# A change to a kernel

A Trainium2 kernel in raw Bass. Each change is traced through the code before it is run; then its result is given, and at the end why.

## The inputs

From the reference program:

~~~python
D_MODEL = 1024
BATCH = 1
SEQ = 512
DEPTH = 1
DEC_BATCH = 1
DEC_SEQ = 32
PAST_LEN = 256
CHUNK = 64
SSM_EXPAND = 2
D_INNER = SSM_EXPAND * D_MODEL
SSM_HEAD_DIM = 64
SSM_HEADS = D_INNER // SSM_HEAD_DIM
SSM_GROUPS = 8
SSM_HPG = SSM_HEADS // SSM_GROUPS
D_STATE = 128
SSM_CONV = 4
CONV_DIM = D_INNER + 2 * SSM_GROUPS * D_STATE
HEAD_DIM = 64
N_HEADS = D_MODEL // HEAD_DIM
N_KV_HEADS = 4
Q_PER_KV = N_HEADS // N_KV_HEADS
WINDOW = 128
PREV_CHUNKS = WINDOW // CHUNK
ROT_DIM = HEAD_DIM // 4
ROPE_THETA = 500000.0
D_FF = ((8 * D_MODEL // 3 + 255) // 256) * 256
FFN_CONV = 3
NORM_EPS = 1e-6
_IN_WIDTHS = (D_INNER, CONV_DIM, SSM_HEADS, N_HEADS * HEAD_DIM, N_KV_HEADS * HEAD_DIM, N_KV_HEADS * HEAD_DIM, 2 * D_MODEL)
IN_SPLITS = tuple(sum(_IN_WIDTHS[:i + 1]) for i in range(len(_IN_WIDTHS) - 1))
IN_WIDTH = sum(_IN_WIDTHS)
kernel_name = 'hybrid_ssd_swa_sink_convffn_stream_step'
~~~

The reference program's inputs, by name, type and shape:

~~~text
x_prompt: float32 [1, 512, 1024]
x_sample: float32 [1, 32, 1024]
cache_k: float32 [1, 1, 128, 4, 64]
cache_v: float32 [1, 1, 128, 4, 64]
state_ssm: float32 [1, 1, 32, 64, 128]
state_conv: float32 [1, 1, 3, 4096]
state_ffn_conv: float32 [1, 1, 2, 2816]
c_prompt: float32 [1, 1024]
c_sample: float32 [1, 1024]
w_ada: float32 [1, 1024, 6144]
b_ada: float32 [1, 6144]
norm_mix_pre: float32 [1, 1024]
norm_mix_post: float32 [1, 1024]
w_in: float32 [1, 1024, 9760]
ssm_conv_w: float32 [1, 4, 4096]
ssm_conv_b: float32 [1, 4096]
ssm_dt_bias: float32 [1, 32]
ssm_a_log: float32 [1, 32]
ssm_d: float32 [1, 32]
ssm_norm: float32 [1, 2048]
attn_sinks: float32 [1, 16]
w_ssm_out: float32 [1, 2048, 1024]
w_att_out: float32 [1, 1024, 1024]
w_out: float32 [1, 1024, 1024]
norm_ffn_pre: float32 [1, 1024]
norm_ffn_post: float32 [1, 1024]
w_ffn_in: float32 [1, 1024, 5632]
ffn_conv_w: float32 [1, 3, 2816]
ffn_conv_b: float32 [1, 2816]
w_ffn_out: float32 [1, 2816, 1024]
~~~

## The kernel

This version passes the check below. Parts that the changes do not touch are left out, as marked.

~~~python
from contextlib import ExitStack
import concourse.bass as bass
import numpy as np
from concourse import mybir
F32 = mybir.dt.float32
F32R = mybir.dt.float32r
ALU = mybir.AluOpType
ACT = mybir.ActivationFunctionType
AX = mybir.AxisListType
P = 128
D = 1024
KB = D // P
T, S = 512, 32
# ... lines 14 to 16 left out
HW = TW // 2
LEAD = 4
GROUPS, HPG, HD, NS = 8, 4, 64, 128
# ... lines 20 to 28 left out
RAW_SLOTS, HL_SLOTS = 3, 2
Y_SLOTS = 4
# ... lines 31 to 36 left out
def halves(ap):
    return ap.rearrange("p (a b) -> p a b", a=2)
# ... lines 39 to 42 left out
def build_layer(nc, i, o, scratch):
# ... lines 44 to 46 left out
    def sems(stack, names):
        return [stack.enter_context(nc.semaphore(n)) for n in names.split()]
    with top:
        psum = top.enter_context(nc.psum_tensor("psum", [P, 8, 512], F32))
# ... lines 51 to 53 left out
        eps_c, one_c = consts[:, 0:1], consts[:, 1:2]
# ... lines 55 to 64 left out
        hp_hi = sb(top, "hp_hi", [P, KB, TW], F32R)
        hp_lo = sb(top, "hp_lo", [P, KB, TW], F32R)
        def slot(s):
            return psum[:, 2 * s:2 * s + 2, 0:HW]
# ... lines 69 to 83 left out
            def load(self, sp, n):
                if not self.raw_ready <= n < len(self.src):
                    return
                if n - RAW_SLOTS >= self.hl_ready:
                    sp.wait_ge(self.lo_done, n - RAW_SLOTS - self.hl_ready + 1)
                sp.dma_start(raw_w[self.raw_slot(n)][:], self.src[n]).then_inc(self.landed[self.raw_slot(n)], 16)
# ... lines 90 to 106 left out
            def split_lo(self, eng, n):
                if not self.splits(n):
                    return
                eng.wait_ge(self.hi_done, n - self.hl_ready + 1)
                eng.tensor_tensor(flat(w_lo[self.hl_slot(n)]), raw_w[self.raw_slot(n)][:],
                                  flat(w_hi[self.hl_slot(n)]).bitcast(F32), ALU.subtract).then_inc(self.lo_done, 1)
# ... lines 113 to 141 left out
            def link(eng, ins):
                count[0] += 1
                ins.then_inc(sem, 1)
                eng.wait_ge(sem, count[0])
# ... lines 146 to 292 left out
        with ExitStack() as loop_st:
# ... lines 294 to 720 left out
            mrg = sb(mrg_st, "mrg", [P, KB, TW], side="right")
            with ExitStack() as st:
# ... lines 723 to 899 left out
                def scan_output(dve, g, c):
# ... lines 901 to 904 left out
                    for t in range(2):
                        ins = dve.scalar_tensor_tensor(out=y[:, t, c0:c0 + L], in0=cv[:, 2 + t, c0:c0 + L],
# ... lines 907 to 909 left out
                def scan_state(dve, g, c):
# ... lines 911 to 916 left out
                    for r in range(HPG):
                        ins = dve.scalar_tensor_tensor(out=h_[:, r, :], in0=h_[:, r, :], scalar=e_b[:, r, c0 + L - 1:c0 + L],
# ... lines 919 to 925 left out
                def dve_group(dve, g, link):
                    at.turn_no = g
                    def taps(t, ks):
                        if ks[0] == 1:
                            dve.wait_ge(tap_s, 4 * g + t + 1)
                        for k in ks:
                            ins = dve.scalar_tensor_tensor(
# ... lines 933 to 1064 left out
                def scan(pe, g, c):
# ... lines 1066 to 1077 left out
                    for r in range(HPG):
                        half, t = r % 2, r // 2
# ... lines 1080 to 1160 left out
                with nc.Block(no_gpsimd_drain=True) as block:
# ... lines 1162 to 1194 left out
                    def _(dve):
                        link = chain(dve_s)
# ... lines 1197 to 1205 left out
            att.close()
            hq_st = ExitStack()
# ... lines 1208 to 1224 stand in the diff
                    [i["w_ffn_out"][n] for n in range(FT)])
# ... lines 1226 to 1242 stand in the diff
                act.activation(halves(dst[:]), slot(bank_slot), ACT.Sqrt, bias=eps_c, scale=scale).then_inc(sem, 1)
            with ExitStack() as ms:
                wide_hi = sb(ms, "y_hi", [P, 16, TW], F32R)
                wide_lo = sb(ms, "y_lo", [P, 16, TW], F32R)
                rs = sb(ms, "y_rstd", [P, 2, TW])
                sq = sb(ms, "ysq", [P, 2, TW])
# ... lines 1249 to 1304 stand in the diff
                    def _(pool):
                        def y_lo(g):
                            for t in range(2):
                                pool.wait_ge(yhi_s, 2 * g + t + 1)
                                pool.tensor_tensor(wide_lo[:, 2 * g + t, :], yl[g % Y_SLOTS][:, t, :],
                                                   wide_hi[:, 2 * g + t, :].bitcast(F32), ALU.subtract).then_inc(ylo_s, 1)
# ... lines 1311 to 1326 stand in the diff
                        def square(g):
                            act.wait_ge(in_y[g % Y_SLOTS], 16 * (g // Y_SLOTS + 1))
                            if g >= 1:
                                act.wait_ge(add_s, g)
# ... lines 1331 to 1341 stand in the diff
                                act.wait_ge(yn_s, 2 * g + t + 1)
                                act.activation(wide_hi[:, 2 * g + t, :], yl[g % Y_SLOTS][:, t, :], ACT.Copy).then_inc(yhi_s, 1)
                        def att_hi(t):
                            act.wait_ge(in_att[AL_BUF[t]], 16 * AL_BUF[0:t + 1].count(AL_BUF[t]))
# ... lines 1346 to 1392 stand in the diff
                        def add_squares(g):
                            dve.wait_ge(sq_s, g + 1)
                            if g >= 2:
                                dve.wait_ge(ss_s, g - 1)
                            dve.tensor_tensor(sq_sum[g % 2][:], sq[:, 0, :], sq[:, 1, :], ALU.add).then_inc(add_s, 1)
                        def gated(m):
                            if m == KB - 1:
                                dve.wait_ge(ev_s, 1)
                            dve.wait_ge(w.used, A0 + m + 1)
                            dve.scalar_tensor_tensor(out=halves(mrg[:, m, :]), in0=halves(mrg[:, m, :]), scalar=1.0, in1=att_slot(m),
                                                     op0=ALU.add, op1=ALU.mult).then_inc(m_s, 1)
                        def att_lo(t):
                            dve.wait_ge(ahi_s, t + 1)
# ... lines 1406 to 1438 stand in the diff
                            dve.wait_ge(mhi_s, t + 1)
# ... lines 1440 to 1451 stand in the diff
                        merged_lo(KB - 1)
                        dve.wait_ge(mlo_s, KB)
                    @block.tensor
                    def _(pe):
                        def tile(s, hi, lo, sums=None, at=None):
                            for k in range(KB):
                                w.multiply(pe, slot(s), hi[:, k, :], lo[:, k, :], k == 0, k == KB - 1)
                                if k == at:
                                    sum_squares(sums)
# ... lines 1461 to 1467 stand in the diff
                            mm.then_inc(ss_s, 1)
                        tile(0, hp_hi, hp_lo)
# ... lines 1470 to 1486 stand in the diff
                            elif m >= 2:
                                pe.wait_ge(m_s, KB + m - 1)
                            for k in range(16):
# ... lines 1490 to 1500 stand in the diff
                            w.half(pe, psum[:, 0, 0:HW], O0, k, hp_hi, hp_lo, 0, w.used)
                        for k in range(KB):
                            w.half(pe, psum[:, 2, 0:HW], O0 + 1, k, hp_hi, hp_lo, 0, w.used)
# ... lines 1504 to 1506 left out
            with ExitStack() as ms:
# ... lines 1508 to 1510 left out
                rs = sb(ms, "ors", [P, TW])
# ... lines 1512 to 1514 left out
                def half_of(t, h):
                    return t[:, h * HW:(h + 1) * HW]
                sqo = [half_of(th, n) for n in range(2)]
                sqx = [half_of(sqx_all[n // 2], n % 2) for n in range(4)]
# ... lines 1519 to 1524 stand in the diff
                in_ada = sems(ms, " ".join(f"o_ada{n}" for n in range(4)))
                row_done, row_s, turn_s = sems(ms, "o_rowdone o_row o_turn")
                ROW_BANK = (5, 7, 1, 3)
                with nc.Block(no_gpsimd_drain=True) as block:
                    @block.sync
                    def _(sp):
                        def load_ada(p):
                            if p >= 4:
                                sp.wait_ge(row_done, p // 2 - 1)
                            sp.dma_start(ada[p % 4][:], i["w_ada"][SCALE2 + p // 2][:, KB // 2 * (p % 2):KB // 2 * (p % 2 + 1), :]).then_inc(
                                in_ada[p % 4], 16)
                        def load_x(c):
                            h, t = divmod(c, KB)
# ... lines 1538 to 1560 stand in the diff
                            load_ada(p)
                        for n in range(5, 7):
# ... lines 1563 to 1568 left out
                    def _(pool):
                        def h_lo(c):
                            h, t = divmod(c, KB)
                            pool.wait_ge(hhi_s, c + 1)
                            pool.tensor_tensor(half_of(hq_lo[:, t, :], h), tmp[c % 3][:, 0:HW], half_of(hq_hi[:, t, :], h).bitcast(F32),
# ... lines 1574 to 1600 stand in the diff
                            act.wait_ge(oss_s, h + 1)
                            root_of(O_BANK[h], h)
# ... lines 1603 to 1605 left out
                        def square(c):
# ... lines 1607 to 1610 left out
                            act.activation(sqx[c % 4], half_of(mrg[:, t, :], h), ACT.Square).then_inc(sqx_s, 1)
                        def row(a):
                            act.wait_ge(row_done, a + 1)
                            if a >= 2:
                                act.wait_ge(turn_s, 1)
                            act.activation(mod_row[:, a % 2, :], psum[:, ROW_BANK[a], :], ACT.Copy).then_inc(row_s, 1)
                        def h_hi(c):
# ... lines 1618 to 1660 stand in the diff
                            square(c)
                        row(2)
# ... lines 1663 to 1666 left out
                        for c in range(8, 16):
                            h_hi(c)
# ... lines 1669 to 1681 stand in the diff
                        def residual(c):
                            h, t = divmod(c, KB)
# ... lines 1684 to 1686 left out
                            for c0, L, g in HALF_RANGES[h]:
                                ins = dve.scalar_tensor_tensor(out=mrg[:, t, c0:c0 + L], in0=mrg[:, t, c0:c0 + L],
# ... lines 1689 to 1691 left out
                        def modulated(c):
# ... lines 1693 to 1696 left out
                            link(dve, dve.tensor_tensor(b[:, 0:HW], half_of(mrg[:, t, :], h), psum[:, X_BANK[h], 0:HW], ALU.mult))
                            for c0, L, g in HALF_RANGES[h]:
# ... lines 1699 to 1715 stand in the diff
                                                           in1=bcast_mid(vecs[:, 2, :], 2), op0=ALU.add, op1=ALU.mult))
# ... lines 1717 to 1733 stand in the diff
                        reciprocal(4, X_BANK[1], 1)
                        for c in range(8, 16):
                            modulated(c)
                    @block.tensor
                    def _(pe):
# ... lines 1739 to 1745 stand in the diff
                            pe.wait_ge(sqx_s, c + 1)
                            sums(X_BANK[h], sqx[c % 4], t == 0, t == KB - 1).then_inc(ssx_s, 1)
                        def row_steps(p):
                            a = p // 2
                            pe.wait_ge(in_ada[p % 4], 16 * (p // 4 + 1))
                            for k in range(KB // 2 * (p % 2), KB // 2 * (p % 2 + 1)):
                                q = k % QUADS
                                mm = pe.matmul(psum[CW * q:CW * (q + 1), ROW_BANK[a], :], c_silu[:, k, :], ada[p % 4][:, k % 4, :],
# ... lines 1754 to 1789 stand in the diff
                        for n in range(4):
                            for k in range(KB):
                                if n == 0:
                                    pe.wait_ge(hlo_s, k + 1)
                                w.half(pe, psum[:, ffn_bank(n), 0:HW], F0 + n, k, hq_hi, hq_lo, 0)
# ... lines 1795 to 1801 stand in the diff
                                x_squares(9)
                            elif n == 2:
# ... lines 1804 to 1815 left out
            tile_s, = sems(st, "z_tile")
            wide_hi = sb(st, "wide_hi", [P, FT - KB, TW], F32R)
            wide_lo = sb(st, "wide_lo", [P, FT - KB, TW], F32R)
            with ExitStack() as ms:
# ... lines 1820 to 1823 left out
                (in_s, fe_s, fcv_s, fth_s, fsl_s, ff_s, fhi_s, flo_s, fst_s, dve_s, z_s, o_s) = sems(
# ... lines 1825 to 1833 left out
                with nc.Block(no_gpsimd_drain=True) as block:
# ... lines 1835 to 1854 left out
                    def _(act):
                        act.wait_ge(z_s, 2)
                        def round_hi(f):
                            act.wait_ge(ff_s, f + 1)
                            act.activation(wide(f, 0), sl[f % 2][:], ACT.Copy).then_inc(fhi_s, 1)
                        for n in range(2 * FT):
                            split_ahead(w.split_hi, act, n)
                            f, up = divmod(n, 2)
                            if not up:
                                act.wait_ge(w.used, F0 + n + 1)
# ... lines 1865 to 1877 left out
                    def _(dve):
                        link = chain(dve_s)
# ... lines 1880 to 1921 left out
            with ExitStack() as ms:
                sq = [sb(ms, f"zsq{n}", [P, TW]) for n in range(2)]
                rs0 = sb(ms, "zrs", [P, TW])
                ev_s, sq_s, ss_s, root_s, y_s, dve_s, o_s = sems(ms, "z_ev z_sq z_ss z_root z_y z_dve z_o")
# ... lines 1926 to 1930 left out
                LAST = KB - 1
                with nc.Block(no_gpsimd_drain=True) as block:
# ... lines 1933 to 1954 left out
                    def _(act):
# ... lines 1956 to 1970 left out
                        for p, (c0, L, bank, sbank) in enumerate(PARTS):
                            act.wait_ge(part_s, p + 1)
                            act.activation(sq[1][:, c0:c0 + L], psum[:, bank, 0:L], ACT.Square).then_inc(sq7_s, 1)
                            for g, (a, b) in enumerate(((c0, min(c0 + L, S0)), (S0, c0 + L))):
                                if a < b:
                                    ins = act.activation(fo[:, LAST, a:b], psum[:, bank, a - c0:b - c0], ACT.Identity, bias=0.0,
                                                         scale=gate[:, 1, LAST, g:g + 1])
# ... lines 1978 to 1981 left out
                    def _(dve):
                        link = chain(dve_s)
                        def gated(t):
                            for c0, L, g in RANGES:
                                ins = dve.tensor_scalar(fo[:, t, c0:c0 + L], fo[:, t, c0:c0 + L], gate[:, 1, t, g:g + 1], None, ALU.mult)
                            ins.then_inc(gated_s, 1)
# ... lines 1988 to 2069 left out
    w_att = chunks(a["w_att_out"][0])
# ... lines 2071 to 2087 left out
    half, theta = 8, 500000.0
# ... lines 2089 to 2146 left out
~~~

## The check

Each version is built for the chip and then run in the instruction-level simulator with its race detector on. The run must end, and the outputs must be finite and agree with the reference within bounds. A version can fail by a data race, a semaphore race, a deadlock, NaN or inf, wrong values, a read of memory that it has not written, or a refusal by the build. The simulator fills memory that was never written with NaN and refuses most reads of bytes that still belong to an earlier tile.

## Change 1, to the kernel above

~~~diff
--- before.py
+++ after.py
@@ -1208,17 +1208,18 @@
             hq_hi = sb(hq_st, "hq_hi", [P, KB, TW], F32R, side="right")
             hq_lo = sb(hq_st, "hq_lo", [P, KB, TW], F32R, side="right")
         with ExitStack() as st:
-            G1, A0 = 0, 3
+            G1, A0 = 0, 4
             N1 = A0 + KB
-            src = [i["w_gate"][8 + KB - 1], i["w_gate"][0], i["w_gate"][1]] + [i["w_att"][m] for m in range(KB)]
+            AHEAD = 3
+            src = [i["w_gate"][8 + KB - 1]] + [i["w_gate"][m] for m in range(AHEAD)] + [i["w_att"][m] for m in range(KB)]
             for m in range(KB):
                 src += [i["w_ssm"][2 * m], i["w_ssm"][2 * m + 1]]
-                if m + 2 < KB:
-                    src.append(i["w_gate"][m + 2])
+                if m + AHEAD < KB:
+                    src.append(i["w_gate"][m + AHEAD])
             def after_ssm(m):
-                return N1 + (3 * m if m < KB - 1 else 3 * m - 1) + 2
+                return N1 + 2 * (m + 1) + min(m, KB - AHEAD)
             def att_slot(m):
-                return slot((m + 1) % 2)
+                return slot(m % 2)
             O0 = len(src)
             F0, Z0, END = O0 + KB, O0 + KB + 2 * FT, O0 + KB + 3 * FT
             src += ([i["w_out"][n] for n in range(KB)] + [i["w_ffn_in"][n] for n in range(2 * FT)] +
@@ -1226,17 +1227,17 @@
             w = Stream(st, "m", src, NCH + GROUPS * GT + 1, True, [])
             free_s, = sems(st, "o_free")
             first, second = w.hl_slot(O0), w.hl_slot(O0 + 1)
-            SECOND_PASS = (2, 3, 4, 5, 0, 1, 6, 7)
-            w.plan.update({O0: first, O0 + 1: second, O0 + 6: 2, O0 + 7: 3})
-            for n in range(4):
-                w.plan[O0 + 2 + n] = w.plan[F0 + n] = 4 + n
+            w.plan.update({O0 + n: (first, second, 4, 5, 6, 7, 2, 3)[n] for n in range(KB)})
+            w.plan.update({F0 + n: (first, second, 4, 5)[n] for n in range(4)})
             for n in range(F0 + 4, END):
-                w.plan[n] = (first, second, 2, 3)[(n - F0) % 4]
+                w.plan[n] = (2, 3, first, second)[(n - F0) % 4]
                 w.wait_free[n] = (w.used, n - 3)
             for n in range(2, KB):
                 w.wait_free[O0 + n] = (None, 0)
-            for n in range(KB):
-                w.wait_free[F0 + n] = (free_s, n + 1)
+            for n, tile in enumerate((0, 1, 2, 3, 6, 7)):
+                w.wait_free[F0 + n] = (free_s, tile + 1)
+            w.wait_free[F0 + 6] = (w.used, F0 + 1)
+            w.wait_free[F0 + 7] = (w.used, F0 + 2)
             tmp = [sb(st, f"tmp{n}", [P, TW]) for n in range(3)]
             th = sb(st, "th", [P, TW])
             def root(act, dst, sem, scale, bank_slot):
@@ -1249,56 +1250,53 @@
                 yl = [sb(ms, f"yl{n}", [P, 2, TW]) for n in range(Y_SLOTS)]
                 sq_sum = tmp[0:2]
                 al0 = sb(ms, "al0", [P, TW])
-                AL_BUF = (0, 1, 2, 3, 0, 1, 2, 0)
-                al_bufs = (al0[:], yl[Y_SLOTS - 1][:, 0, :], yl[Y_SLOTS - 1][:, 1, :], rs[:, 1, :])
+                AL_BUF = (0, 1, 2, 3, 4, 5, 2, 3)
+                al_bufs = (th[:], tmp[2][:], rs[:, 1, :], al0[:], yl[Y_SLOTS - 1][:, 0, :], yl[Y_SLOTS - 1][:, 1, :])
                 al = [al_bufs[b] for b in AL_BUF]
-                ths = [th, tmp[2]]
-                ATT_DVE = (0, 1, 2, 3, 6, 7)
+                ths = [th[:], tmp[2][:], rs[:, 1, :]]
+                ATT_DVE = 4
                 snorm = sb(ms, "snorm", [P, 16])
                 (in_c, yn_s, yhi_s, ylo_s, th_s, m_s, dve_s, ahi_s, alo_s, alo_pool, ev_s, sq_s, add_s, ss_s, root_s, rec_s,
                  mhi_s, mlo_s) = sems(
                     ms, "m_c m_yn m_yhi m_ylo m_th m_m m_dve m_ahi m_alo m_alop m_ev m_sq m_add m_ss m_root m_rec m_mhi m_mlo")
-                in_att = sems(ms, " ".join(f"m_att{n}" for n in range(4)))
+                in_att = sems(ms, " ".join(f"m_att{n}" for n in range(6)))
                 in_y = sems(ms, " ".join(f"m_y{n}" for n in range(Y_SLOTS)))
                 def sum_slot(g):
                     return slot(3 - g % 2)
                 def wait_att_lo(eng, t):
-                    if t in ATT_DVE:
-                        eng.wait_ge(alo_s, ATT_DVE.index(t) + 1)
+                    if t < ATT_DVE:
+                        eng.wait_ge(alo_s, t + 1)
                     else:
-                        eng.wait_ge(alo_pool, t - 3)
+                        eng.wait_ge(alo_pool, t + 1 - ATT_DVE)
                 with nc.Block(no_gpsimd_drain=True) as block:
                     @block.sync
                     def _(sp):
                         def load_y(g):
                             sp.dma_start(flat(yl[g % Y_SLOTS]), scratch["y"][g * P:(g + 1) * P, :]).then_inc(in_y[g % Y_SLOTS], 16)
                         def load_att(t):
-                            if t >= 4:
+                            if t >= 6:
                                 wait_att_lo(sp, max(n for n in range(t) if AL_BUF[n] == AL_BUF[t]))
                             sp.dma_start(al[t], scratch["att"][:, t, :]).then_inc(in_att[AL_BUF[t]], 16)
+                        load_att(0)
                         load_y(0)
-                        load_att(0)
+                        load_att(1)
                         load_y(1)
-                        load_att(1)
-                        load_att(2)
-                        load_att(3)
+                        w.load(sp, RAW_SLOTS)
+                        for t in range(2, 6):
+                            load_att(t)
                         sp.dma_start(snorm[:], i["ssm_norm"]).then_inc(in_c, 16)
-                        load_att(4)
-                        w.load(sp, RAW_SLOTS)
+                        w.load(sp, RAW_SLOTS + 1)
                         load_y(2)
-                        load_att(5)
                         load_att(6)
-                        w.load(sp, RAW_SLOTS + 1)
                         load_att(7)
                         w.load(sp, RAW_SLOTS + 2)
                         wait_att_lo(sp, 5)
-                        wait_att_lo(sp, 6)
                         load_y(3)
                         w.load(sp, RAW_SLOTS + 3)
                         for g in range(Y_SLOTS, GROUPS):
-                            w.load(sp, RAW_SLOTS + g)
                             sp.wait_ge(ylo_s, 2 * (g - Y_SLOTS + 1))
                             load_y(g)
+                            w.load(sp, RAW_SLOTS + g)
                         for n in range(RAW_SLOTS + GROUPS, O0 + RAW_SLOTS):
                             w.load(sp, n)
                     @block.gpsimd
@@ -1311,16 +1309,20 @@
                         def att_lo(t):
                             pool.wait_ge(ahi_s, t + 1)
                             pool.tensor_tensor(hq_lo[:, t, :], al[t], hq_hi[:, t, :].bitcast(F32), ALU.subtract).then_inc(alo_pool, 1)
-                        for n in range(A0 + 1):
+                        for n in range(A0):
                             w.split_lo(pool, n)
                         att_lo(4)
                         att_lo(5)
+                        w.split_lo(pool, A0)
+                        att_lo(6)
                         w.split_lo(pool, A0 + 1)
-                        for m in range(GROUPS + 1):
-                            w.split_lo(pool, A0 + m + 2)
-                            if m >= 1:
-                                y_lo(m - 1)
-                        for n in range(A0 + GROUPS + 3, O0 + HL_SLOTS):
+                        att_lo(7)
+                        y_lo(0)
+                        y_lo(1)
+                        for m in range(2, GROUPS):
+                            w.split_lo(pool, A0 + m)
+                            y_lo(m)
+                        for n in range(A0 + GROUPS, O0 + HL_SLOTS):
                             w.split_lo(pool, n)
                     @block.scalar
                     def _(act):
@@ -1331,11 +1333,9 @@
                             act.activation(sq[:], yl[g % Y_SLOTS][:], ACT.Square).then_inc(sq_s, 1)
                         def y_root(g):
                             act.wait_ge(ss_s, g + 1)
-                            if g == 1:
-                                wait_att_lo(act, 3)
-                            elif g >= 2:
-                                act.wait_ge(yn_s, 2 * (g - 1))
-                            act.activation(halves(rs[:, g % 2, :]), sum_slot(g), ACT.Sqrt, bias=eps_c,
+                            if g >= 1:
+                                act.wait_ge(rec_s, g)
+                            act.activation(halves(rs[:, 0, :]), sum_slot(g), ACT.Sqrt, bias=eps_c,
                                            scale=1.0 / (2 * P)).then_inc(root_s, 1)
                         def y_hi(g):
                             for t in range(2):
@@ -1346,47 +1346,59 @@
                             act.activation(hq_hi[:, t, :], al[t], ACT.Copy).then_inc(ahi_s, 1)
                         def gate_tanh(m, n, src):
                             act.wait_ge(w.used, n + 1)
-                            if m >= 2:
-                                act.wait_ge(m_s, KB + m - 1)
-                            act.activation(halves(ths[m % 2][:]), src, ACT.Tanh, scale=0.5).then_inc(th_s, 1)
+                            if m < AHEAD:
+                                wait_att_lo(act, (0, 1, 6)[m])
+                            else:
+                                act.wait_ge(m_s, KB + m - AHEAD + 1)
+                            act.activation(halves(ths[m % AHEAD]), src, ACT.Tanh, scale=0.5).then_inc(th_s, 1)
                         w.split_hi(act, 1)
+                        att_hi(0)
                         square(0)
-                        att_hi(0)
                         act.wait_ge(w.used, G1 + 1)
                         act.activation(halves(mrg[:, KB - 1, :]), slot(0), ACT.Tanh, scale=0.5).then_inc(ev_s, 1)
                         w.split_hi(act, 2)
+                        att_hi(1)
                         y_root(0)
                         square(1)
-                        for t in range(1, 4):
-                            att_hi(t)
-                        w.split_hi(act, A0)
-                        gate_tanh(0, 1, slot(1))
+                        att_hi(2)
+                        att_hi(3)
+                        w.split_hi(act, 3)
                         att_hi(4)
                         att_hi(5)
-                        w.split_hi(act, A0 + 1)
+                        y_root(1)
+                        gate_tanh(0, 1, slot(1))
+                        w.split_hi(act, A0)
                         gate_tanh(1, 2, slot(0))
                         att_hi(6)
+                        y_hi(0)
+                        square(2)
+                        w.split_hi(act, A0 + 1)
                         att_hi(7)
-                        y_root(1)
-                        square(2)
-                        for m in range(GROUPS + 1):
-                            if m >= 1:
-                                y_hi(m - 1)
-                            if m < GROUPS:
-                                w.split_hi(act, A0 + m + 2)
+                        gate_tanh(2, 3, slot(1))
+                        y_root(2)
+                        y_hi(1)
+                        square(3)
+                        for m in range(GROUPS):
+                            if m + 3 < GROUPS:
+                                y_root(m + 3)
+                            w.split_hi(act, A0 + m + 2)
                             if m + 2 < GROUPS:
-                                y_root(m + 2)
-                            if m + 3 < GROUPS:
-                                square(m + 3)
-                        for n in range(21):
-                            w.split_hi(act, N1 + n + 2)
-                            if n % 3 == 2 and n < 18:
-                                gate_tanh(n // 3 + 2, N1 + n, slot(2))
-                        for t in range(KB):
-                            if t == KB - 1:
-                                w.split_hi(act, O0 + 1)
+                                y_hi(m + 2)
+                            if m + 4 < GROUPS:
+                                square(m + 4)
+                        def merged_hi(t):
                             act.wait_ge(m_s, KB + t + 1)
                             act.activation(hp_hi[:, t, :], mrg[:, t, :], ACT.Copy, scale=0.5).then_inc(mhi_s, 1)
+                        for n in range(20):
+                            if n in (17, 18, 19):
+                                for t in range(2 * (n - 17), 2 * (n - 16)):
+                                    merged_hi(t)
+                            w.split_hi(act, N1 + n + 2)
+                            if n % 3 == 2 and n < 15:
+                                gate_tanh(n // 3 + AHEAD, N1 + n, slot(2))
+                        merged_hi(6)
+                        w.split_hi(act, O0 + 1)
+                        merged_hi(7)
                     @block.vector
                     def _(dve):
                         link = chain(dve_s)
@@ -1406,33 +1418,29 @@
                             dve.tensor_tensor(hq_lo[:, t, :], al[t], hq_hi[:, t, :].bitcast(F32), ALU.subtract).then_inc(alo_s, 1)
                         def y_reciprocal(g):
                             dve.wait_ge(root_s, g + 1)
-                            dve.reciprocal(rs[:, g % 2, :], rs[:, g % 2, :]).then_inc(rec_s, 1)
+                            dve.reciprocal(sum_slot(g), halves(rs[:, 0, :])).then_inc(rec_s, 1)
                         def y_norm(g):
                             dve.wait_ge(rec_s, g + 1)
                             for t in range(2):
                                 y = yl[g % Y_SLOTS][:, t, :]
-                                dve.scalar_tensor_tensor(out=y, in0=y, scalar=snorm[:, 2 * g + t:2 * g + t + 1], in1=rs[:, g % 2, :],
-                                                         op0=ALU.mult, op1=ALU.mult).then_inc(yn_s, 1)
+                                dve.scalar_tensor_tensor(out=halves(y), in0=halves(y), scalar=snorm[:, 2 * g + t:2 * g + t + 1],
+                                                         in1=sum_slot(g), op0=ALU.mult, op1=ALU.mult).then_inc(yn_s, 1)
+                        att_lo(0)
                         add_squares(0)
-                        att_lo(0)
+                        att_lo(1)
                         y_reciprocal(0)
                         add_squares(1)
-                        for t in range(1, 4):
-                            att_lo(t)
+                        att_lo(2)
+                        att_lo(3)
                         dve.wait_ge(in_c, 16)
                         y_norm(0)
-                        att_lo(6)
-                        att_lo(7)
-                        y_reciprocal(1)
-                        y_norm(1)
-                        add_squares(2)
-                        add_squares(3)
-                        for g in range(2, GROUPS):
+                        for g in range(1, GROUPS):
                             y_reciprocal(g)
-                            if g + 2 < GROUPS:
-                                add_squares(g + 2)
-                            gated(g - 2)
+                            if g + 1 < GROUPS:
+                                add_squares(g + 1)
                             y_norm(g)
+                            if g >= 2:
+                                gated(g - 2)
                         gated(KB - 2)
                         gated(KB - 1)
                         def merged_lo(t):
@@ -1440,12 +1448,15 @@
                             dve.scalar_tensor_tensor(out=hp_lo[:, t, :], in0=mrg[:, t, :], scalar=0.5, in1=hp_hi[:, t, :].bitcast(F32),
                                                      op0=ALU.mult, op1=ALU.subtract).then_inc(mlo_s, 1)
                         for m in range(KB):
-                            if m == KB - 1:
-                                for t in range(KB - 1):
+                            if m == KB - 2:
+                                for t in range(2):
+                                    merged_lo(t)
+                            elif m == KB - 1:
+                                for t in range(2, KB - 1):
                                     merged_lo(t)
                             dve.wait_ge(th_s, m + 1)
                             dve.wait_ge(w.used, after_ssm(m))
-                            link(dve, dve.scalar_tensor_tensor(out=halves(tmp[0][:]), in0=halves(ths[m % 2][:]), scalar=1.0, in1=slot(m % 2),
+                            link(dve, dve.scalar_tensor_tensor(out=halves(tmp[0][:]), in0=halves(ths[m % AHEAD]), scalar=1.0, in1=slot(m % 2),
                                                                op0=ALU.add, op1=ALU.mult))
                             dve.tensor_tensor(mrg[:, m, :], mrg[:, m, :], tmp[0][:], ALU.add).then_inc(m_s, 1)
                             dve.wait_ge(m_s, 8 + m + 1)
@@ -1461,7 +1472,7 @@
                         def sum_squares(g):
                             pe.wait_ge(add_s, g + 1)
                             if g >= 2:
-                                pe.wait_ge(root_s, g - 1)
+                                pe.wait_ge(yn_s, 2 * (g - 1))
                             for hh in range(2):
                                 mm = pe.matmul(sum_slot(g)[:, hh, :], ones[:], sq_sum[g % 2][:, hh * HW:(hh + 1) * HW],
                                                start=True, stop=True)
@@ -1470,17 +1481,20 @@
                         tile(1, hp_hi, hp_lo, 0, 2)
                         pe.wait_ge(ev_s, 1)
                         tile(0, hp_hi, hp_lo, 1, 4)
+                        pe.wait_ge(th_s, 1)
+                        tile(1, hp_hi, hp_lo)
+                        SUMS = {(0, 0): 2, (0, 7): 3, (1, 7): 4, (3, 0): 5, (4, 1): 6, (5, 2): 7}
                         for m in range(KB):
                             if m < 2:
-                                pe.wait_ge(th_s, m + 1)
+                                pe.wait_ge(th_s, m + 2)
                             else:
                                 pe.wait_ge(m_s, m - 1)
                             for k in range(KB):
                                 if m == 0:
                                     wait_att_lo(pe, k)
                                 w.multiply(pe, att_slot(m), hq_hi[:, k, :], hq_lo[:, k, :], k == 0, k == KB - 1)
-                                if k == 3 and m + 2 < GROUPS:
-                                    sum_squares(m + 2)
+                                if (m, k) in SUMS:
+                                    sum_squares(SUMS[m, k])
                         for m in range(KB):
                             if m == 0:
                                 pe.wait_ge(m_s, KB)
@@ -1490,11 +1504,11 @@
                                 if m == 0:
                                     pe.wait_ge(ylo_s, k + 1)
                                 w.multiply(pe, slot(m % 2), wide_hi[:, k, :], wide_lo[:, k, :], k == 0, k == 15)
-                            if m + 2 < KB:
+                            if m + AHEAD < KB:
                                 if m == 0:
-                                    pe.wait_ge(root_s, GROUPS)
+                                    pe.wait_ge(yn_s, 2 * GROUPS)
                                 else:
-                                    pe.wait_ge(th_s, m + 2)
+                                    pe.wait_ge(th_s, m + AHEAD)
                                 tile(2, hp_hi, hp_lo)
                         for k in range(KB):
                             pe.wait_ge(mlo_s, k + 1)
@@ -1519,6 +1533,11 @@
                 xl = [half_of(xl_all[n // 2], n % 2) for n in range(4)]
                 HALF_RANGES = [[(0, HW, 0)], [(HW, T - HW, 0), (S0, S, 1)]]
                 O_BANK, X_BANK = (4, 5), (6, 7)
+                OUT = ([(0, 0), (0, 1), (1, 0), (1, 1)] + [(0, m) for m in range(2, KB)] + [(1, m) for m in range(2, KB)])
+                def evicted(h, m):
+                    return OUT.index((h, m)) + 1
+                def added(e):
+                    return (0, 1, 1, 2)[e] if e < 4 else e - 1
                 (add_s, ev_s, sqo_s, oss_s, sqx_s, ssx_s, root_s, x_s, h_s, hhi_s, dve_s, hlo_s) = sems(
                     ms, "o_add o_ev o_sqo o_oss o_sqx o_ssx o_root o_x o_h o_hhi o_dve o_hlo")
                 x_in = sems(ms, " ".join(f"o_xin{n}" for n in range(4)))
@@ -1538,23 +1557,23 @@
                             if c >= 4:
                                 sp.wait_ge(x_s, c - 3)
                             sp.dma_start(xl[c % 4], i["x"][:, t, h * HW:(h + 1) * HW]).then_inc(x_in[c % 4], 16)
-                        w.load(sp, O0 + 3)
-                        load_ada(0)
-                        w.load(sp, O0 + 4)
-                        load_ada(1)
-                        w.load(sp, O0 + 5)
+                        for n in range(3, 6):
+                            w.load(sp, O0 + n)
                         for c in range(4):
                             load_x(c)
                         w.load(sp, O0 + 6)
+                        load_ada(0)
+                        w.load(sp, O0 + 7)
+                        load_ada(1)
+                        w.load(sp, F0)
                         load_ada(2)
-                        w.load(sp, O0 + 7)
+                        w.load(sp, F0 + 1)
                         load_ada(3)
-                        for n in range(3):
+                        for n in range(2, 4):
                             w.load(sp, F0 + n)
                         for c in range(4, 8):
                             load_x(c)
-                        for n in range(3, 5):
-                            w.load(sp, F0 + n)
+                        w.load(sp, F0 + 4)
                         for c in range(8, 12):
                             load_x(c)
                         for p in range(4, 8):
@@ -1574,27 +1593,28 @@
                                                ALU.subtract).then_inc(hlo_s, 1)
                         for n in range(2, KB + 4):
                             w.split_lo(pool, O0 + n)
-                        for c in range(KB):
+                        for c in range(5):
                             h_lo(c)
                         w.split_lo(pool, F0 + 4)
+                        for c in range(5, KB):
+                            h_lo(c)
                         w.split_lo(pool, F0 + 5)
                         for c in range(KB, 2 * KB):
                             h_lo(c)
                         pool.wait_ge(hlo_s, 2 * KB)
                     @block.scalar
                     def _(act):
-                        def out_tile(c):
-                            h, j = divmod(c, KB)
-                            t = SECOND_PASS[j] if h else j
-                            bank = 2 * (j % 2) + h
+                        def out_tile(h, m):
+                            e = OUT.index((h, m))
+                            bank = 2 * (m % 2) + h
                             if h:
-                                act.wait_ge(free_s, j + 1)
+                                act.wait_ge(free_s, m + 1)
                             else:
-                                act.wait_ge(w.used, O0 + j + 1)
-                            if c >= 2:
-                                act.wait_ge(add_s, 7 * h + j - 2 if j >= 3 else 7 * h + 1 if j == 2 else 6 + j)
-                            act.activation(sqo[c % 2], psum[:, bank, 0:HW], ACT.Square).then_inc(sqo_s, 1)
-                            act.activation(half_of(mrg[:, t, :], h), psum[:, bank, 0:HW], ACT.Copy).then_inc(ev_s, 1)
+                                act.wait_ge(w.used, O0 + m + 1)
+                            if e >= 2:
+                                act.wait_ge(add_s, added(e - 2) if e >= 3 and e != 4 else added(e - 1))
+                            act.activation(sqo[e % 2], psum[:, bank, 0:HW], ACT.Square).then_inc(sqo_s, 1)
+                            act.activation(half_of(mrg[:, m, :], h), psum[:, bank, 0:HW], ACT.Copy).then_inc(ev_s, 1)
                         def root_of(bank, h):
                             act.activation(half_of(rs, h), psum[:, bank, 0:HW], ACT.Sqrt, bias=eps_c, scale=1.0 / D).then_inc(root_s, 1)
                         def out_root(h):
@@ -1618,43 +1638,44 @@
                             h, t = divmod(c, KB)
                             act.wait_ge(h_s, c + 1)
                             act.activation(half_of(hq_hi[:, t, :], h), tmp[c % 3][:, 0:HW], ACT.Copy).then_inc(hhi_s, 1)
-                        for m in range(KB):
-                            if m + 2 < KB:
-                                w.split_hi(act, O0 + m + 2)
-                            out_tile(m)
+                        w.split_hi(act, O0 + 2)
+                        out_tile(0, 0)
+                        out_tile(0, 1)
+                        w.split_hi(act, O0 + 3)
+                        out_tile(1, 0)
+                        out_tile(1, 1)
+                        for m in range(2, KB):
+                            w.split_hi(act, O0 + m + 2)
+                            out_tile(0, m)
                         row(0)
                         out_root(0)
-                        w.split_hi(act, F0)
-                        out_tile(8)
+                        out_tile(1, 2)
                         square(0)
+                        w.split_hi(act, F0 + 2)
                         square(1)
-                        w.split_hi(act, F0 + 1)
-                        out_tile(9)
+                        out_tile(1, 3)
                         square(2)
                         square(3)
+                        row(1)
+                        w.split_hi(act, F0 + 3)
                         square(4)
-                        row(1)
-                        w.split_hi(act, F0 + 2)
-                        out_tile(10)
+                        out_tile(1, 4)
                         square(5)
                         square(6)
                         square(7)
-                        w.split_hi(act, F0 + 3)
                         x_root(0)
-                        out_tile(11)
+                        out_tile(1, 5)
                         h_hi(0)
                         h_hi(1)
-                        out_tile(12)
+                        out_tile(1, 6)
                         h_hi(2)
                         h_hi(3)
                         h_hi(4)
-                        out_tile(13)
+                        w.split_hi(act, F0 + 4)
+                        out_tile(1, 7)
                         h_hi(5)
                         h_hi(6)
                         h_hi(7)
-                        out_tile(14)
-                        w.split_hi(act, F0 + 4)
-                        out_tile(15)
                         out_root(1)
                         w.split_hi(act, F0 + 5)
                         for c in range(8, 12):
@@ -1669,13 +1690,13 @@
                     @block.vector
                     def _(dve):
                         link = chain(dve_s)
-                        def add_out(c):
-                            h, j = divmod(c, KB)
-                            dve.wait_ge(sqo_s, c + 1)
-                            if j >= 2:
-                                dve.wait_ge(add_s, 7 * h + j - 1)
+                        def add_out(h, m):
+                            e = OUT.index((h, m))
+                            dve.wait_ge(sqo_s, e + 1)
+                            if m >= 2:
+                                dve.wait_ge(add_s, added(e) - 1)
                             total = half_of(out_sum, h)
-                            dve.tensor_tensor(total, sqo[(c - 1) % 2] if j == 1 else total, sqo[c % 2], ALU.add).then_inc(add_s, 1)
+                            dve.tensor_tensor(total, sqo[(e - 1) % 2] if m == 1 else total, sqo[e % 2], ALU.add).then_inc(add_s, 1)
                         def reciprocal(count, bank, h):
                             dve.wait_ge(root_s, count)
                             link(dve, dve.reciprocal(psum[:, bank, 0:HW], half_of(rs, h)))
@@ -1699,17 +1720,20 @@
                                 part = b[:, c0 - h * HW:c0 - h * HW + L]
                                 ins = dve.tensor_scalar(part, part, gain[:, 1, t, g:g + 1], mod[:, 24 + t, g:g + 1], ALU.mult, ALU.add)
                             ins.then_inc(h_s, 1)
-                        for c in range(1, KB):
-                            add_out(c)
+                        add_out(0, 1)
+                        add_out(1, 1)
+                        for m in range(2, KB):
+                            add_out(0, m)
                         reciprocal(1, O_BANK[0], 0)
-                        for t in range(3):
+                        residual(0)
+                        residual(1)
+                        add_out(1, 2)
+                        for t in range(2, 5):
                             residual(t)
-                        add_out(9)
-                        for t in range(3, 6):
+                        add_out(1, 3)
+                        for t in range(5, 8):
                             residual(t)
-                        add_out(10)
-                        residual(6)
-                        residual(7)
+                        add_out(1, 4)
                         dve.wait_ge(turn_s, 1)
                         link(dve, add_bias(dve, 4 * KB, KB, 0))
                         link(dve, dve.scalar_tensor_tensor(out=gain[:, 1], in0=mod[:, 4 * KB:5 * KB, :], scalar=1.0,
@@ -1717,17 +1741,15 @@
                         reciprocal(2, X_BANK[0], 0)
                         modulated(0)
                         modulated(1)
-                        add_out(11)
+                        add_out(1, 5)
                         modulated(2)
                         modulated(3)
                         modulated(4)
-                        add_out(12)
+                        add_out(1, 6)
                         modulated(5)
                         modulated(6)
                         modulated(7)
-                        add_out(13)
-                        add_out(14)
-                        add_out(15)
+                        add_out(1, 7)
                         reciprocal(3, O_BANK[1], 1)
                         for c in range(8, 16):
                             residual(c)
@@ -1739,7 +1761,7 @@
                         def sums(bank, src, first, last):
                             return pe.matmul(psum[:, bank, 0:HW], ones[:], src, start=first, stop=last)
                         def out_squares(h):
-                            pe.wait_ge(add_s, 7 * (h + 1))
+                            pe.wait_ge(add_s, added(OUT.index((h, KB - 1))))
                             sums(O_BANK[h], half_of(out_sum, h), True, True).then_inc(oss_s, 1)
                         def x_squares(c):
                             h, t = divmod(c, KB)
@@ -1754,36 +1776,38 @@
                                                start=k < QUADS, stop=k >= KB - QUADS)
                             if p % 2:
                                 mm.then_inc(row_done, 1)
+                        for m in range(2):
+                            for k in range(KB):
+                                w.half(pe, psum[:, 2 * m + 1, 0:HW], O0 + m, k, hp_hi, hp_lo, 1, free_s)
                         for m in range(2, KB):
-                            pe.wait_ge(ev_s, m - 1)
+                            pe.wait_ge(ev_s, evicted(0, m - 2))
                             for k in range(KB):
                                 w.half(pe, psum[:, 2 * (m % 2), 0:HW], O0 + m, k, hp_hi, hp_lo, 0, w.used)
                             if m >= 6:
                                 row_steps(m - 6)
-                        mid = {0: (3, lambda: out_squares(0)), 2: (3, lambda: x_squares(1)), 3: (3, lambda: x_squares(4)),
-                               4: (3, lambda: x_squares(7))}
-                        for j, m in enumerate(SECOND_PASS):
-                            if j >= 2:
-                                pe.wait_ge(ev_s, KB + j - 1)
+                        for m in range(2, KB):
+                            pe.wait_ge(ev_s, evicted(1, m - 2))
                             for k in range(KB):
-                                w.half(pe, psum[:, 2 * (j % 2) + 1, 0:HW], O0 + m, k, hp_hi, hp_lo, 1, free_s)
-                                if j in mid and mid[j][0] == k:
-                                    mid[j][1]()
-                            if j < 2:
-                                row_steps(2 + j)
-                            if j == 1:
+                                w.half(pe, psum[:, 2 * (m % 2) + 1, 0:HW], O0 + m, k, hp_hi, hp_lo, 1, free_s)
+                                if (m, k) == (2, 3):
+                                    out_squares(0)
+                                elif (m, k) == (4, 3):
+                                    x_squares(2)
+                                elif (m, k) == (5, 3):
+                                    x_squares(7)
+                            if m < 4:
+                                row_steps(m)
+                            if m == 3:
                                 x_squares(0)
-                            elif j == 2:
-                                pe.wait_ge(ev_s, KB)
+                                x_squares(1)
+                            elif m == 4:
+                                pe.wait_ge(ev_s, evicted(0, KB - 1))
                                 for a in range(2):
                                     pe.wait_ge(row_s, a + 1)
                                     mm = turn_rows(pe, 0, 8 * a, mod_row[:, a, :])
                                 mm.then_inc(turn_s, 1)
-                                x_squares(2)
-                                x_squares(3)
-                            elif j == 3:
-                                x_squares(5)
-                                x_squares(6)
+                                for c in range(3, 7):
+                                    x_squares(c)
                         def ffn_bank(n):
                             f, up = divmod(n, 2)
                             return 2 * (2 * up + f % 2)
@@ -1795,7 +1819,7 @@
                                 if n == 0 and k == 4:
                                     out_squares(1)
                             if n == 1:
-                                pe.wait_ge(ev_s, 2 * KB)
+                                pe.wait_ge(ev_s, len(OUT))
                                 row_steps(4)
                                 row_steps(5)
                                 x_squares(8)
~~~

### Trace

1. The diff, hunk by hunk.
 - Streams: `A0` 3→4, `AHEAD = 3`, a new `src` order, `after_ssm`, and `att_slot` = `slot(m % 2)`.
 - Plan: `w.plan` and `wait_free` for O0.. and F0...
 - Merge buffers: `al_bufs` on `th`, `tmp[2]`, `rs[:, 1]`, `al0`, `yl[3]`; `ths` of three; six `in_att` semaphores.
 - Merge block: SP order, Pool order, ACT order (`y_root`, `gate_tanh`, `merged_hi`). On DVE, the reciprocal goes to PSUM and two `merged_lo` move to `m == KB - 2`. On PE, a fourth gate tile and the `SUMS` table.
 - Out block: `OUT` order, `added`, `evicted`, banks 0–3, `row_steps`, `x_squares`, loads.

2. Stream numbers. Entries are 0 = gate 15, 1–3 = gates 0–2, 4–11 = att, N1 = 12. The ssm triples put gate m+3 at N1+3m+2 for m<5. The count is 4+8+16+5 = 33, as before (3+8+16+6), so O0 keeps its number. `after_ssm(5)` = 12+12+5 = N1+17, which is right since m=5 holds N1+15 and 16; m=7 gives N1+21. ACT splits 1, 2, 3, 4, 5, then 6–13, then 14–33, then 34. Pool covers 0–11, then 12–34. SP covers 3–35. No gap.

3. Do the att buffers collide with the tanh buffers? `gate_tanh(0)` writes `th` after `wait_att_lo(0)`, m=1 writes `tmp[2]` after 1, and m=2 writes `rs[:, 1]` after 6 (`alo_pool` ≥ 3, from Pool order 4, 5, 6). For m≥3 it waits `m_s` ≥ KB+m-2, the merge m-3 that read that buffer. `load_att(6)` waits for low part 2 and `load_att(7)` for 3. `load_y(3)` waits `alo_pool` ≥ 2. Closed.

4. The reciprocal in PSUM: `dve.reciprocal(sum_slot(g), halves(rs[:, 0, :]))` writes fp32, and `y_norm` has one PSUM tensor input; the Trainium skill (PSUM) allows one per VectorE instruction. ACT's read of the slot precedes through `root_s`. `rs[:, 0]` is rewritten only after `rec_s` ≥ g. PE rewrites the slot after `yn_s` ≥ 2(g-1), that is y_norm(g-2). `tile(2, ...)` first waits `yn_s` ≥ 16. Closed.

5. Gate and att slots on PE. Slot 0 takes n=0, then n=2 after `ev_s`, then att 0 after `th_s` ≥ 2. Slot 1 takes n=1, then n=3 after `th_s` ≥ 1, then att 1 after `th_s` ≥ 3. Att m≥2 waits `m_s` ≥ m-1, which is gated(m-2). Closed.

6. Does the `SUMS` order deadlock? (0,0) needs square 2, which ACT reaches after `gate_tanh(1)` and y_hi(0). (0,7) needs square 3, after `gate_tanh(2)` (needs used 4 and att_lo 6), y_root(2) (fed by (0,0)) and y_hi(1). (1,7) needs square 4, whose y load waits `ylo_s` ≥ 2, and Pool does y_lo(0) after att_lo(7). (3,0), (4,1) and (5,2) follow y_root 4, 5, 6 in ACT's loop. At m=1 gated(1) needs used 6, which PE reaches before (1,7). No cycle.

7. ACT's merged_hi writes `hp_hi` at n=17 while gate tiles read `hp_hi`. The last gate tile is N1+14, and `gate_tanh(7, N1+14, ...)` on ACT waits `w.used` ≥ N1+15 first. DVE's `hp_lo` writes wait `mhi_s`, so they follow. Closed for `hp_hi` and `hp_lo`.

8. Progress of that tail. At n=17 ACT waits `m_s` ≥ 10, at n=18 12, at n=19 14. DVE at m=6 waits `mhi_s` ≥ 2, which ACT supplies at n=17. At m=7 it needs `mhi_s` ≥ 7, from `merged_hi(6)` after merge 6. No deadlock.

9. What did the moved `merged_lo(0)` and `merged_lo(1)` guard? PE after the ssm loop runs `for k in range(KB): pe.wait_ge(mlo_s, k + 1)`, then `w.half(pe, psum[:, 0, 0:HW], O0, k, ...)`. That writes bank 0, part of `slot(0)`. The last DVE reader of slot 0 is merge 6, `in1=slot(m % 2)` with m=6. Before the change, all of merged_lo(0..6) came at m=7, after `dve.wait_ge(m_s, 8 + m + 1)` of m=6, so `mlo_s` ≥ 1 implied merge 6 had finished. Now `if m == KB - 2: for t in range(2): merged_lo(t)` stands before merge 6 on DVE. `mlo_s` reaches 2 before merge 6 has read slot 0.

10. Does another wait order merge 6 before O0's k=0 write? Each candidate:
 - PE at ssm m=7 waits `m_s` ≥ KB+m-1 = 14, and merge 6 makes it 15.
 - ACT splits O0 (33 = N1+19+2) at n=19 after `merged_hi(4)` and `merged_hi(5)`, that is `m_s` ≥ 14. `merged_hi(6)`, which waits 15, comes after that split.
 - Pool's `split_lo(33)` follows `hi_done` only; its other work is done by then.
 - SP's load of O0 waits on `lo_done`.
 - `w.used` runs towards DVE, not away from it, and the last `th_s` count that PE waits for, 7, is raised by `gate_tanh(6)`, which follows only `m_s` ≥ 12.
 So k=0 and k=1 of O0 may write bank 0 on all partitions while merge 6 may still read it; the first ordering arrives at k=2 (`mlo_s` ≥ 3). The body of `w.half` is left out, but its operands are the stream's hi and lo, whose semaphores are covered above.

11. How likely is physical overlap? Merge 6 starts at used = N1+19 = 31, and PE then has tiles 31 and 32, so DVE will normally be done. The ordering is nonetheless timing only, and the Trainium skill (PSUM) says a semaphore must guard by bank × quadrant, since the hardware neither arbitrates nor stalls. Merge 7 reads slot 1 (banks 2, 3), and bank 2 is written only after the k loop has taken `mlo_s` = 8. That half is safe.

12. Out block plan: F0, F0+1 take the slots of O0, O0+1 after `free_s` ≥ 1, 2. F0+2, F0+3 take 4, 5 after `free_s` ≥ 3, 4. F0+4, F0+5 take 2, 3 after 7, 8. F0+6, F0+7 wait used F0+1, F0+2. The second pass raises `free_s` in tile order 0..7. Closed.

13. `OUT` order against ACT: (0,0), (0,1), (1,0), (1,1), (0,2..7), (1,2..7), identical. `evicted(0, 7)` = 10 guards `turn_rows` on bank 0, and `len(OUT)` = 16 guards `row_steps(4)` on bank 1. `added`: e=3 gives 2, e=4 gives 3, e=15 gives 14. For e=4 `sqo[0]` was last read by add 2, as (1,1) adds both squares, and the wait is `added(3)` = 2. For e=2, `added(1)` = 1 covers `sqo[0]`. Closed.

14. Weighing. The queues progress, and the values would normally be right. The one fault is bank 0: DVE's merge 6 reads it, and PE's first O0 matmuls write it, with no semaphore between them on any schedule. A race detector that follows semaphores should report it at the end of the merge block, before any output is compared.

Verdict before the run: it fails with a data race (chance of passing: 10 in 100).

### Result

The version failed with a data race.

~~~text
PsumBankConflict: PSUM bank conflict (core 0): PE WRITE(psum) and the earlier DVE READ(psum) both use PSUM bank 0, partitions 0-31, and nothing orders them: the earlier instruction is DVE instruction #1013 and engine PE is only synchronized with DVE instructions through #1011.
Prior Instruction I-9406 : DVE TensorScalarPtr wait:S[m_used]>=31 out=[dt.float32@tmp0_set:[[548, 128], [1, 548]]] in=[dt.float32@th_set:[[548, 128], [1, 548]], 1, dt.float32@psum_set:[[4096, 128], [512, 2], [1, 274]]] op0=AluOpType.add reverse0=False op1=AluOpType.mult reverse1=False apply_transpose=False is_tensor_scalar_addr=False is_scalar_tensor_tensor=True is_tensor_tensor_scan=False negate_second_output=False  update:S[m_dve]++1
Current Instruction I-11125 :  PE Matmult wait:S[m_lo]>=33 out=[dt.float32@psum_set:[[4096, 128], [1, 274]]] in=[dt.float32r@hp_hi_set:[[4384, 128], [1, 274]], dt.float32r@w_hi1_set:[[1024, 128], [1, 128]]] start_tensor_calc=True stop_tensor_calc=False tile_size=(128, 128) tile_position=(0, 0) 
~~~

## Trying a fix

Step 9 found this fault. The DVE read waiting `S[m_used]>=31` is merge 6 (`after_ssm(6)` = 31), #1013; PE, writing bank 0, is synchronized only through #1011, likely `merged_lo(0)`. A repair needs a PE wait for merge 6, `m_s` ≥ 15; the early low parts can stay. Bank 2 already has `mlo_s` ≥ 8.

~~~diff
--- before.py
+++ after.py
@@ -1511,4 +1511,5 @@
                                     pe.wait_ge(th_s, m + AHEAD)
                                 tile(2, hp_hi, hp_lo)
+                        pe.wait_ge(m_s, 2 * KB - 1)
                         for k in range(KB):
                             pe.wait_ge(mlo_s, k + 1)
~~~

The eight `gated` calls and merges 0 to 6 raise `m_s` to 15, so PE writes bank 0 only after merge 6 has read it. Merge 6 needs `w.used` ≥ 31 and `th_s` ≥ 7, both supplied before this wait, so no cycle arises. Merge 7's increment follows DVE's own wait for 15, so the count is safe. The remaining risk is a second fault hidden in the reordered out block, where the printed counts agree. Chance of passing: 84 in 100.

The patched version passed the check.

The pass confirms the added order: PE's first O0 write now follows merge 6's slot 0 read. The patch cures the race in the simulator; it was not run on a chip. It gives up the overlap of O0's k=0 and k=1 with merge 6, including its final add into `mrg`, which reads no PSUM. The early low parts stay. The label of #1011 as `merged_lo(0)` is the try's inference, which the run does not test.

## Why change 1 failed

The deciding rule comes from the message and the Trainium skill (PSUM): accesses by two engines to one bank and quadrant must be ordered by a semaphore, directly or through a chain of waits. In the passing kernel, DVE's program order ran `merged_lo(0..6)` after merge 6, so the first `mlo_s` count also implied that slot 0 had been read.

On a chip, nothing arbitrates: an overlap raises `PSUM_COLLISION` and corrupts data. Whether the two overlap there is not run.

The trace in hindsight. Steps 9 and 10 decided it, and both hold: the first named the lost guard, the second showed that PE's last wait on `m_s`, 14, stops one merge short. Step 10 set aside the left-out body of `w.half`, and the message bears that out: the matmul's own wait, on `m_lo`, does not order it after the read. The patched version passes with one added wait, so no second fault showed in the simulator in what steps 3 to 8, 12 and 13 closed. Step 11's view that DVE "will normally be done" is not run.

To carry over. When work that signals another engine is moved earlier in a queue, list what its semaphore also implied by program order, here the last DVE read of a PSUM bank. Then check that the engine overwriting that bank still waits for that read, directly or through another wait.
